# A change to a kernel

A Trainium2 kernel in raw Bass. Each change is traced through the code before it is run; then its result is given, and at the end why.

## The inputs

From the reference program:

~~~python
D_MODEL = 1024
BATCH = 1
SEQ = 1024
DEPTH = 1
DEC_BATCH = 8
DEC_SEQ = 8
PAST_LEN = 2048
PAGE_SIZE = 128
HEAD_DIM = 64
N_RWKV_HEADS = 8
RWKV_WIDTH = N_RWKV_HEADS * HEAD_DIM
N_Q_HEADS = 8
N_KV_HEADS = 2
GROUP = N_Q_HEADS // N_KV_HEADS
ATT_WIDTH = N_Q_HEADS * HEAD_DIM
KV_WIDTH = N_KV_HEADS * HEAD_DIM
MIX_WIDTH = RWKV_WIDTH + ATT_WIDTH
DECAY_LORA = 64
AAA_LORA = 64
GATE_LORA = 128
RWKV_COLS = 3 * RWKV_WIDTH + DECAY_LORA + AAA_LORA + GATE_LORA
IN_COLS = RWKV_COLS + ATT_WIDTH + 2 * KV_WIDTH
RWKV_SPLITS = (RWKV_WIDTH, 2 * RWKV_WIDTH, 3 * RWKV_WIDTH,
               3 * RWKV_WIDTH + DECAY_LORA, 3 * RWKV_WIDTH + DECAY_LORA + AAA_LORA)
WINDOW = 128
ROPE_THETA = 500000.0
ROPE_DIM = HEAD_DIM // 4
D_FF = 2816
N_ADA = 9
NORM_EPS = 1e-5
LNX_EPS = 64e-5
NEG_INF = -1e30
kernel_name = 'hymba_rwkv7_swa_sink_macaron_adaln_step'
~~~

The reference program's inputs, by name, type and shape:

~~~text
x_prompt: float32 [1, 1024, 1024]
x_sample: float32 [8, 8, 1024]
c_prompt: float32 [1, 1024]
c_sample: float32 [8, 1024]
state_wkv: float32 [1, 8, 8, 64, 64]
state_shift: float32 [1, 8, 1792]
cache_k: float32 [1, 8, 128, 2, 64]
cache_v: float32 [1, 8, 128, 2, 64]
w_ada: float32 [1, 1024, 9216]
b_ada: float32 [1, 9216]
norm_ffn1: float32 [1, 1024]
ffn1_w_gu: float32 [1, 1024, 5632]
ffn1_w_down: float32 [1, 2816, 1024]
norm_mix: float32 [1, 1024]
w_in: float32 [1, 1024, 2560]
mu_shift: float32 [1, 1792]
rwkv_w0: float32 [1, 512]
rwkv_w2: float32 [1, 64, 512]
rwkv_a0: float32 [1, 512]
rwkv_a2: float32 [1, 64, 512]
rwkv_g2: float32 [1, 128, 512]
rwkv_k_k: float32 [1, 512]
rwkv_k_a: float32 [1, 512]
rwkv_r_k: float32 [1, 8, 64]
ln_x_w: float32 [1, 512]
ln_x_b: float32 [1, 512]
attn_sinks: float32 [1, 8]
w_out: float32 [1, 1024, 1024]
norm_ffn2: float32 [1, 1024]
ffn2_w_gu: float32 [1, 1024, 5632]
ffn2_w_down: float32 [1, 2816, 1024]
norm_final: float32 [1024]
~~~

## The kernel

This version passes the check below. Parts that the changes do not touch are left out, as marked.

~~~python
from contextlib import ExitStack
import numpy as np
import concourse.bass as bass
from concourse import mybir
F32 = mybir.dt.float32
F32R = mybir.dt.float32r
ALU = mybir.AluOpType
ACT = mybir.ActivationFunctionType
AX = mybir.AxisListType
P = 128
D = 1024
KD = D // P
NP_TOK = 1024
NSEQ = 8
TSEQ = 8
NS_TOK = NSEQ * TSEQ
T = NP_TOK + NS_TOK
# ... lines 18 to 21 left out
PAIRS = RW // P
# ... lines 23 to 29 left out
NT = len(TILES)
# ... lines 31 to 33 left out
ROWS2 = [("mu_shift", UC), ("rwkv_w0", PAIRS), ("rwkv_a0", PAIRS), ("rwkv_k_k", PAIRS), ("rwkv_k_a", PAIRS),
         ("rwkv_r_k", PAIRS), ("ln_x_w", PAIRS), ("ln_x_b", PAIRS)]
def row_starts(rows):
    at, out = 0, {}
# ... lines 38 to 44 left out
KB = 1024
TB = T * 4
CONST_AT = BASE
X_AT = BASE + 17 * KB
HH_AT = X_AT + KD * TB
HL_AT = HH_AT + KD * TB
WT_AT = HL_AT + KD * TB
ACT_AT = WT_AT + 64 * KB
TMP_AT = ACT_AT + 4 * TB
# ... lines 54 to 60 left out
def make_constants():
# ... lines 62 to 64 left out
    out = {
# ... lines 66 to 69 left out
        "head_sum": blk * 1.0,
# ... lines 71 to 73 left out
    before, upto = lo[:, None] < lc[None, :], lo[:, None] <= lc[None, :]
# ... lines 75 to 79 left out
    out["lev1T"] = out["lev1"].T
# ... lines 81 to 97 left out
def scan_keep():
    keep = np.ones((P, T), np.float32)
# ... lines 100 to 102 left out
def rope_tables():
# ... lines 104 to 106 left out
    cos, sin = np.ones((P, T), np.float32), np.zeros((P, T), np.float32)
# ... lines 108 to 119 left out
class Core:
    def __init__(self, nc, dram, ctx):
# ... lines 122 to 140 left out
        self.x = self.at("x", X_AT, [P, KD, T])
        self.hh = self.at("hh", HH_AT, [P, KD, T], F32R)
        self.hl = self.at("hl", HL_AT, [P, KD, T], F32R)
        self.au = self.at("au", R1_AT + 2 * PAIRS * TB, [P, 10 + UC, T])
        self.aa, self.u = self.au[:, 0:PAIRS], self.au[:, 10:]
# ... lines 146 to 156 left out
        self.qkv = self.at("qkv", QKV_AT, [P, 6, T])
    def at(self, name, off, shape, dt=F32):
        assert off % 4 == 0 and off + 4 * int(np.prod(shape[1:])) <= END, name
        return self.nc.alloc_sbuf_tensor_at(name, shape, dt, offset=off)
    def c(self, name):
        a, n = CONST_COL[name]
        return self.const[:, a:a + n]
    def sem(self, name):
        sem = self.nc.alloc_semaphore(name)
# ... lines 166 to 173 left out
    def p2(self, name, i):
        return self.par2[:, AT2[name] + i:AT2[name] + i + 1]
# ... lines 176 to 179 left out
def over_tokens(ap):
    return ap.unsqueeze(2).broadcast_to([P, NSEQ, TSEQ])
class Ada:
# ... lines 183 to 209 left out
    def copy(self, dve, n):
        dve.wait_ge(self.used, 4 * n + 4)
        dve.tensor_copy(self.k.mod_rows[:], self.bank[:, 0:256]).then_inc(self.rows, 1)
    def add(self, dve, n, i, out):
        k = self.k
        at = slice(KD * i, KD * i + KD) if isinstance(i, int) else bass.ds(KD * i, KD)
        dve.wait_ge(self.turned, n + 1)
        dve.tensor_tensor(k.mods[:, at, :].rearrange("p (j h) s -> p j h s", h=2),
                          out.rearrange("p (h j s) -> p j h s", h=2, j=4)[:, :, :, 0:9],
                          k.par1[:, at].rearrange("p (j h) -> p j h", h=2).unsqueeze(3).broadcast_to([P, 4, 2, 9]),
                          ALU.add).then_inc(self.added, 1)
        dve.drain()
    def add_half(self, dve, half, out):
        k = self.k
        dve.wait_ge(self.turned, half + 1)
        for i in range(2):
            at = slice(KD * i + KD // 2 * half, KD * i + KD // 2 * half + KD // 2)
            ins = dve.tensor_tensor(k.mods[:, at, :].rearrange("p (j h) s -> p j h s", h=2),
                                    out.rearrange("p (h j s) -> p j h s", h=2, j=4)[:, 2 * i:2 * i + 2, :, 0:9],
                                    k.par1[:, at].rearrange("p (j h) -> p j h", h=2).unsqueeze(3).broadcast_to([P, 2, 2, 9]),
# ... lines 230 to 232 left out
def finish_mods(dve, k, i):
    mods = k.mods[:, KD * i:KD * i + KD, :]
    if i in NORM_OF:
        g = k.par1[:, AT1[NORM_OF[i]]:AT1[NORM_OF[i]] + KD].unsqueeze(2).broadcast_to([P, KD, 9])
# ... lines 237 to 240 left out
class Norm:
# ... lines 242 to 258 left out
    def squares(self, act, t, j, after=None):
# ... lines 260 to 341 left out
    def samples(self, dve):
        k, (a, n) = self.k, self.spans(NT - 1)
        ts4 = self.ts[:].rearrange("p c (s t) -> p c s t", t=TSEQ)
        def over(i):
            return k.mods[:, i * KD:(i + 1) * KD, 1:9].unsqueeze(3).broadcast_to([P, KD, NSEQ, TSEQ])
        dve.tensor_tensor(self.ts[:], k.x[:, :, NP_TOK:T],
                          self.bank[NT - 1][:, n:n + NS_TOK].unsqueeze(1).broadcast_to([P, KD, NS_TOK]), ALU.mult)
# ... lines 349 to 353 left out
        dve.tensor_copy(k.hh[:, :, NP_TOK:T], self.ts[:])
        dve.drain()
        dve.tensor_tensor(k.hl[:, :, NP_TOK:T], self.ts[:], k.hh[:, :, NP_TOK:T].bitcast(F32), ALU.subtract
# ... lines 357 to 392 left out
        ins = pe.matmul(out, wl, rh, start=False, stop=(n == last))
    return ins
def add_gated(dve, k, i_gate, c, tile, bank, scratch):
# ... lines 396 to 402 left out
    ins = dve.scalar_tensor_tensor(x[:, a:a + np_], bank[:, 0:np_], gate[:, 0:1], x[:, a:a + np_], ALU.mult, ALU.add)
    if np_ < n:
        ins = dve.tensor_tensor(per_seq(scratch), per_seq(bank[:, np_:n]), over_tokens(gate[:, 1:9]), ALU.mult)
        dve.drain()
        dve.tensor_tensor(x[:, NP_TOK:T], x[:, NP_TOK:T], scratch, ALU.add)
    return ins
class Inputs:
    NX = NP_TOK // P + 1
    def __init__(self, k, norm, ada):
        self.k, self.norm, self.ada, self.turned = k, norm, ada, k.psum[7][:, 256:512]
# ... lines 413 to 421 left out
    def tokens(self, j):
        return min(P, T - P * j)
# ... lines 424 to 431 left out
    def sync_second(self, sp):
        k, d, early = self.k, self.k.dram, sum(CONST_COL["spread"])
        for half in range(2):
            for q in range(4):
                self.ada.load_half(sp, half, q, 4 * half + q)
    def sync_third(self, sp):
# ... lines 438 to 440 left out
        for q in range(4):
            if q >= 2:
                sp.wait_ge(self.ada.used, 8 + q - 1)
            self.ada.load(sp, 2, q, 8 + q % 2)
# ... lines 445 to 449 left out
        for names, tile, at in ((ROWS1, self.rows1, AT1), (ROWS2, self.rows2, AT2)):
# ... lines 451 to 456 left out
    def pe(self, pe):
        k, norm, ada, ident = self.k, self.norm, self.ada, self.k.c("ident")
# ... lines 459 to 490 left out
        ada.turn(pe, 0, self.turned)
# ... lines 492 to 494 left out
    def half_product(self, pe, half, q):
        self.ada.product(pe, q, 4 * half + q, 2)
    def act(self, act):
        k, norm = self.k, self.norm
        def evac(j):
            n = self.tokens(j)
            act.wait_ge(self.x_turned, j + 1)
            act.copy(k.x[:, 0:4, P * j:P * j + n], k.psum[2 * (j % 2)][:, 0:4 * n].rearrange("p (c t) -> p c t", t=n)
# ... lines 503 to 521 left out
    def dve(self, dve):
        k, norm, ada = self.k, self.norm, self.ada
# ... lines 524 to 542 left out
    def dve_mods(self, dve, half):
        k = self.k
        self.ada.add_half(dve, half, self.turned)
        at = KD // 2 * half
        mods, g = k.mods[:, KD + at:KD + at + KD // 2, :], AT1[NORM_OF[1]] + at
        dve.scalar_tensor_tensor(mods, mods, 1.0, k.par1[:, g:g + KD // 2].unsqueeze(2).broadcast_to([P, KD // 2, 9]),
# ... lines 549 to 552 left out
class OutWeights:
    SPLITS = (43520, 24 * KB, 32 * KB, 51712)
    def __init__(self, k):
        self.w = k.dram["w_out"][0]
        self.first = k.at("w_out_first", X_AT + 18 * TB, [P, KD, P])
# ... lines 558 to 561 left out
        self.hi_done, self.lo_done = k.sem("w_out_hi_done"), k.sem("w_out_lo_done")
# ... lines 563 to 565 left out
        at = bass.ds(f, 1)
# ... lines 567 to 683 left out
def ffn(k, name, w_gu, w_down, i_shift):
# ... lines 685 to 687 left out
    FC = 2
    NGRP = D_FF // P // FC
    NU = FC * NT
# ... lines 691 to 697 left out
    a_hi = k.at(f"{name}_a_hi", ACT_AT, [P, FC, T], F32R)
    a_lo = k.at(f"{name}_a_lo", ACT_AT + 2 * TB, [P, FC, T], F32R)
# ... lines 700 to 710 left out
    if first:
        ada = Ada(k, "ada", [at + KD // 2 * TB * half + 8 * KB * s for half in range(2) for at in (HH_AT, HL_AT) for s in range(2)] + [WT_AT + KB * a for a in (40, 48)], 7)
        late = Ada(k, "late", [WT_AT + 40 * KB], 7)
        late_turned = k.psum[0][:, 0:256]
        inputs = Inputs(k, norm, ada)
        win = k.win = InWeights(k)
# ... lines 717 to 719 left out
        gate, gate_turned, gate_n = ada, inputs.turned, 2
# ... lines 721 to 727 left out
    with nc.Block() as block:
        @block.sync
        def _(sp):
# ... lines 731 to 745 left out
            else:
                for n in range(2, KD):
                    sp.wait_ge(wo.lo_done, n - 1)
# ... lines 749 to 785 left out
            if first:
                sp.wait_ge(up_lo_done, FC * NGRP)
                win.load(sp, 0, win.first[0])
                win.load(sp, 1, win.first[1])
# ... lines 790 to 792 left out
            else:
                sp.wait_ge(up_lo_done, FC * NGRP)
                sp.dma_start(outputs.weight[:], k.dram["norm_final"].rearrange("(o n) -> o n", o=1).broadcast_to([P, D])
# ... lines 796 to 798 left out
        def _(pool):
# ... lines 800 to 806 left out
            def out_low(n):
                pool.wait_ge(wo.hi_done, n + 1)
                pool.tensor_tensor(wo.lo[n % 4], wo.raw[n % 2][:], wo.hi[n % 4].bitcast(F32), ALU.subtract).then_inc(wo.lo_done, 1)
# ... lines 810 to 841 left out
            if first:
                win.low(pool, 0)
                mix.odd_lows(pool, 0)
                win.low(pool, 1)
# ... lines 846 to 849 left out
        def _(pe):
            def up(g, j, t, halves=(0, 1)):
                (a, n), u = TILES[t], NT * j + t
                for h in halves:
                    free, done = ((gate_free, gate_mm), (up_free, up_mm))[h]
                    pe.wait_ge(free, NU * g + u + 1)
# ... lines 856 to 858 left out
            def down(g, t, c, banks=4):
                a, n = TILES[t]
                if c == 0:
                    pe.wait_ge(act_done, NU * g + NT * (FC - 1) + t + 1)
# ... lines 863 to 868 left out
            def output_projection():
                for v, (n, t) in enumerate(OUT_ORDER):
                    a, w = TILES[t]
                    pe.wait_ge(wo.lo_done, n + 1)
# ... lines 873 to 918 left out
            def first_unit():
                first_chunks(0, (0,))
                pe.wait_ge(ada.added, 1)
# ... lines 922 to 928 left out
                ada.turn(pe, 1, inputs.turned)
# ... lines 930 to 959 left out
            def last_group():
# ... lines 961 to 966 left out
                if not first:
                    for c in range(KD):
                        down(g, 0, c)
                    pe.wait_ge(gate_free, NU * NGRP + 2)
                    pe.wait_ge(up_free, NU * NGRP + 2)
# ... lines 972 to 992 left out
                for n, out in enumerate((k.psum[0], k.psum[3])):
                    hi, lo = win.split_of(n)
                    pe.wait_ge(win.lo_done, n + 1)
                    three_passes(pe, out[:, 0:TW], [(hi[:, c], lo[:, c], k.hh[:, c, 0:TW], k.hl[:, c, 0:TW]) for c in range(KD)]
                                 ).then_inc(win.mm_done, 1)
# ... lines 998 to 1011 left out
        def _(act):
            def swish(g, u):
                n = TILES[u % NT][1]
                act.wait_ge(gate_mm, NU * g + u + 1)
                act.wait_ge(up_free, NU * g + u + 1)
# ... lines 1017 to 1027 left out
            else:
                act.dma_start(k.x[:, 4:8], k.dram["x_spill"][:, 4:8]).then_inc(k.x_back, 16)
                act.wait_ge(k.wkv_out, 16 * (2 * PAIRS + 1))
                for n in range(1, KD):
# ... lines 1032 to 1034 left out
                    act.copy(wo.hi[n % 4], wo.raw[n % 2][:]).then_inc(wo.hi_done, 1)
# ... lines 1036 to 1045 left out
            for u in range(1 if first else 0, NU):
                swish(0, u)
            with act.Fori(1, NGRP) as g:
                for u in range(NU):
# ... lines 1050 to 1063 left out
        def _(dve):
# ... lines 1065 to 1074 left out
            def gated(g, u):
                j, (a, n) = u // NT, TILES[u % NT]
                dve.wait_ge(gate_free, NU * g + u + 3)
                dve.wait_ge(up_mm, NU * g + u + 1)
# ... lines 1079 to 1089 left out
            def group(g, modulation=False):
                for u in range(NU):
                    gated(g, u)
                    if u % NT == NT - 1:
                        j = u // NT
                        up_head(j, FC * g + FC + j + 1, NU * g + NT * (j + 1))
                    if modulation and u == 4:
                        late.copy(dve, g)
# ... lines 1098 to 1102 left out
            def output_projection():
                dve.wait_ge(k.x_back, 32)
                for v, (n, t) in enumerate(OUT_ORDER):
                    if v == 20:
                        norm.inverse(dve, 0)
                    if v == 23:
                        gate.copy(dve, 0)
# ... lines 1110 to 1122 left out
            def first_group():
                for u in range(NU):
# ... lines 1125 to 1137 left out
            def last_group():
                g = NGRP - 1
                for u in range(NU):
# ... lines 1141 to 1157 left out
                win.high(dve, 0)
# ... lines 1159 to 1182 left out
                dve.tensor_tensor(k.x[:, :, NP_TOK:T], k.x[:, :, NP_TOK:T], last_scratch[:], ALU.add)
                dve.drain().then_inc(x_final, 2)
                win.high(dve, 1)
# ... lines 1186 to 1191 left out
            if first:
                up_head(0, 1, None)
                ada.copy(dve, 0)
# ... lines 1195 to 1197 left out
                ada.copy(dve, 1)
# ... lines 1199 to 1207 left out
                gate.copy(dve, gate_n)
# ... lines 1209 to 1217 left out
class InWeights:
    def __init__(self, k):
# ... lines 1220 to 1222 left out
        self.wkv = w[:, U_COLS + RW:].rearrange("(k p) (f n) -> p f k n", p=P, n=P)
        self.first = [k.at(f"w_in_first{j}", WT_AT + 4 * KB * j, [P, KD, P]) for j in range(2)]
        self.raw = [k.at(f"w_in_raw{j}", R2_AT + 4 * KB * j, [P, KD, P]) for j in range(2)]
        hi = [k.at(f"w_in_hi{j}", at, [P, KD, P], F32R) for j, at in enumerate((GATE_AT, GATE_AT + 8 * KB, WT_AT + 40 * KB))]
        lo = [k.at(f"w_in_lo{j}", at, [P, KD, P], F32R) for j, at in enumerate((GATE_AT + 4 * KB, GATE_AT + 12 * KB, WT_AT + 44 * KB))]
        self.hi, self.lo = hi, lo
        self.loaded = [k.sem(f"w_in_loaded{j}") for j in range(2)]
        self.hi_done, self.lo_done, self.mm_done = (k.sem(f"w_in_{n}_done") for n in ("hi", "lo", "mm"))
    def raw_of(self, n):
        return self.first[n] if n < 2 else self.raw[n % 2]
    def split_of(self, n):
        return (self.hi[2], self.lo[2]) if n == 0 else (self.hi[n % 2], self.lo[n % 2])
    def load(self, sp, n, raw):
        f, sem = WIN_ORDER[n], self.loaded[n % 2]
        if UC <= f < UC + 4:
            for h in range(2):
                sp.dma_start(raw[:, :, HD * h:HD * h + HD], self.wq[:, f - UC, :, h]).then_inc(sem, 16)
        else:
            sp.dma_start(raw[:], self.wu[:, f] if f < UC else self.wkv[:, f - UC - 4]).then_inc(sem, 32)
    def high(self, dve, n):
        dve.wait_ge(self.loaded[n % 2], 32 * (n // 2 + 1))
        dve.tensor_copy(self.split_of(n)[0][:], self.raw_of(n)[:]).then_inc(self.hi_done, 1)
    def low(self, pool, n):
        hi, lo = self.split_of(n)
        pool.wait_ge(self.hi_done, n + 1)
        pool.tensor_tensor(lo[:], self.raw_of(n)[:], hi[:].bitcast(F32), ALU.subtract).then_inc(self.lo_done, 1)
QKV_AT = X_AT
R1_AT = X_AT + 6 * TB
U_AT = WT_AT
R2_AT = U_AT + 60 * KB
GATE_AT = R2_AT + TB + 4 * RW + 4 * PAIRS * P
WIN_ORDER = [14, 15, 16, 17, 18, 19, 12, 13, 4, 5, 6, 7, 0, 1, 2, 3, 8, 9, 10, 11]
N_QKV = 6
U_SLOTS = NT * (len(WIN_ORDER) - N_QKV)
ATT_UNITS = [(b, cp) for b in range(NP_TOK // WINDOW) for cp in range(2)]
SAMPLE = 6
ATT_UNITS.insert(SAMPLE, (None, None))
NA = len(ATT_UNITS)
NK = WINDOW + TSEQ
UNITS = [(t, m) for t in range(len(UTILES)) for m in range(PAIRS)]
NU = len(UNITS)
def sums_to_rows(k, pe, bank, m, sq):
    for t, (a, n) in enumerate(UTILES):
        ins = pe.matmul(bank[32 * t:32 * t + 8, 0:n], k.c("to_rows")[:, 8 * m:8 * m + 8], sq[:, a:a + n],
                        start=(m == 0), stop=(m == PAIRS - 1))
    return ins
def row_to_heads(k, pe, out, m, t, rows):
    r, n = slice(32 * t, 32 * t + 8), UTILES[t][1]
    return pe.matmul(out[:, 0:n], k.c("from_rows")[r, P * m:P * m + P], rows[r, 0:n], start=True, stop=True)
def rows_to_heads(k, pe, banks, m, rows):
    for t in range(len(UTILES)):
        ins = row_to_heads(k, pe, banks[t], m, t, rows)
    return ins
def rwkv_keys(k, win, u_last, max_done, ss_done, t_done, o_done, kk_ready, last_done):
    d = k.dram
    C = float(np.exp(-0.5))
    k.bb = k.at("bb", R1_AT + PAIRS * TB, [P, PAIRS, T])
# ... lines 1280 to 1285 stand in the diff
        k.sem(f"pr_{n}") for n in ("lora_mm", "rates_done", "back_mm", "kk_done", "kf_done"))
    sum_done, exp_done, b_done, bonus_in, bonus_mm, bonus_done, scaled = (
        k.sem(f"pr_{n}") for n in ("sum_done", "exp_done", "b_done", "bonus_in", "bonus_mm", "bonus_done", "scaled"))
    rk_done = k.sem("pr_rk_done")
    KEEP_FROM = NP_TOK - TW_U
    KEEP0 = [0 if a < UTILES[-1][0] else a - KEEP_FROM for a, n in UTILES]
    NT_U = len(UTILES)
    def cut(tensor, m, t):
        a, n = UTILES[t]
        return tensor[:, m, a:a + n]
    def spans(t):
        a, n = UTILES[t]
        out = [(0, min(a + n, NP_TOK) - a, HD)]
        if a + n > NP_TOK:
            out.append((NP_TOK - a, n, TSEQ))
        return out
    def lora_bank(n):
        return k.psum[(0, 1, 5)[n % 3]]
    BACK_BANKS = (2, 3, 4, 6)
    BACK_AT = {1: (0, 1, 2), 2: (3, 4), 3: (5, 6, 7), 4: (8, 9), 5: (10, 11)}
    def back_bank(q):
        return k.psum[BACK_BANKS[q % len(BACK_BANKS)]]
    def inv_bank(i):
        return k.psum[2 + i % 2][:, 0:UTILES[UNITS[i][0]][1]]
    def prd_bank(i):
        return k.psum[4 if i % 2 == 0 else 7][:, 0:UTILES[UNITS[i][0]][1]]
    def bonus_bank(i):
        return k.psum[i % 2][:, 0:UTILES[UNITS[i][0]][1]]
    def sync_part(sp):
        for s in range(3, 8):
            sp.wait_ge(ada.used, s - 2)
            ada.load(sp, 6 + s // 4, s % 4, s % 3)
        sp.wait_ge(k.shift_out, 32)
    def tensor_part(pe, turn_last):
        def lora(i):
            t, m = UNITS[i]
            a, n = UTILES[t]
            for h, r in enumerate(HALVES):
                n_before = 2 * i + h
                if n_before >= 3:
                    pe.wait_ge(rates_done, n_before - 2)
                elif n_before == 2:
                    pe.wait_ge(ss_done, 1)
                else:
                    pe.wait_ge(u_last, U_SLOTS - 2 + n_before)
                pe.matmul(lora_bank(2 * i + h)[:, 0:n], w2a2[r, P * m:P * m + P], k.u[r, 12, a:a + n], start=True, stop=True
                          ).then_inc(lora_mm, 1)
        def modulation(n):
            if n:
                pe.wait_ge(ada.rows, n)
            else:
                pe.wait_ge(last_done, 1)
            for s in range(4 * n, 4 * n + 4):
                ada.product(pe, s % 4, s % 3, s // 3 + 1)
        def back(q):
            if q == 0:
                pe.wait_ge(u_last, U_SLOTS)
                pe.wait_ge(max_done, NA)
                pe.wait_ge(kk_ready, 1)
            elif q == 3:
                pe.wait_ge(t_done, 2 * NA)
            elif q >= len(BACK_BANKS):
                pe.wait_ge(kk_done, q + 1 - len(BACK_BANKS))
            m, t = divmod(q, NT_U)
            row_to_heads(k, pe, back_bank(q), m, t, k.kk_rows).then_inc(back_mm, 1)
        def bonus(i):
            t, m = UNITS[i]
            pe.wait_ge(bonus_in, i + 1)
            if i >= 2:
                pe.wait_ge(bonus_done, i - 1)
            pe.matmul(bonus_bank(i), head_rk[:, m], cut(k.bon, m, t), start=True, stop=True).then_inc(bonus_mm, 1)
        pe.wait_ge(k.lora_in, 32)
        for i in range(NU):
            lora(i)
            for q in BACK_AT.get(i, ()):
                back(q)
            if i == PAIRS + 3:
                pe.wait_ge(kk_done, NU)
                turn_last(pe)
        pe.wait_ge(rates_done, 2 * NU)
        modulation(0)
        pe.wait_ge(rk_done, 1)
        for i in range(NU):
# ... lines 1369 to 1376 stand in the diff
            t, m = UNITS[i]
            n = UTILES[t][1]
            act.wait_ge(lora_mm, 2 * i + 1)
            act.activation(cut(log_d, m, t), lora_bank(2 * i)[:, 0:n], ACT.Sigmoid, bias=k.p2("rwkv_w0", m)).then_inc(rates_done, 1)
            act.wait_ge(lora_mm, 2 * i + 2)
            act.activation(cut(k.bb, m, t), lora_bank(2 * i + 1)[:, 0:n], ACT.Sigmoid, bias=k.p2("rwkv_a0", m)
                           ).then_inc(rates_done, 1)
        def key_factors(t, pairs=range(PAIRS)):
            for m in pairs:
                act.wait_ge(rates_done, 2 * (PAIRS * t + m) + 2)
                act.activation(cut(k.bon, m, t), cut(k.bb, m, t), ACT.Identity, scale=k.p2("rwkv_k_a", m),
                               bias=k.one_ka[:, m:m + 1]).then_inc(kf_done, 1)
        def exps(i):
            t, m = UNITS[i]
            act.wait_ge(sum_done, NU if i == 1 else i + 1)
            if i >= 2:
                act.wait_ge(scaled, i - 1)
            else:
                act.wait_ge(kk_done, NU)
            act.activation(prd_bank(i), cut(log_d, m, t), ACT.Exp, scale=-C)
            act.activation(inv_bank(i), cut(log_d, m, t), ACT.Exp, scale=C).then_inc(exp_done, 1)
        def chunk_ends(t):
            a = UTILES[t][0]
            for at, (n0, n1, step) in zip((a // HD, NP_TOK // HD), spans(t)):
                act.activation(k.p_end[:, :, at:at + (n1 - n0) // step], log_d[:, :, a + n0 + step - 1:a + n1:step],
                               ACT.Exp, scale=-C)
        def first_columns(t):
            a = UTILES[t][0]
            act.wait_ge(b_done, PAIRS * (t + 1))
            for n0, n1, step in spans(t):
                starts = k.aa[:, :, a + n0:a + n1:step]
                act.activation(starts, starts, ACT.Copy, scale=-1.0)
        def bonus(i):
# ... lines 1410 to 1420 stand in the diff
            for m in range(PAIRS):
                i = PAIRS * t + m
                exps(i)
                if i >= 6:
                    bonus(i - 6)
            chunk_ends(t)
            first_columns(t)
            if t == 0:
                key_factors(2)
        for i in range(NU - 6, NU):
            bonus(i)
    def vector_part(dve):
        def keys(m):
            for t in range(NT_U):
                q = NT_U * m + t
                dve.wait_ge(back_mm, q + 1)
                dve.scalar_tensor_tensor(cut(k.aa, m, t), cut(k.u, 4 + m, t), k.p2("rwkv_k_k", m),
                                         back_bank(q)[:, 0:UTILES[t][1]], ALU.mult, ALU.mult).then_inc(kk_done, 1)
        def log_sum(i):
            t, m = UNITS[i]
            a, n = UTILES[t]
            dve.wait_ge(rates_done, 2 * i + 1)
            dve.tensor_tensor_scan(cut(log_d, m, t), k.psum[7][:, KEEP0[t]:KEEP0[t] + n], cut(log_d, m, t), 0.0, ALU.mult, ALU.add
                                   ).then_inc(sum_done, 1)
# ... lines 1445 to 1477 stand in the diff
                if n:
                    finish_mods(dve, k, 6 + n)
# ... lines 1480 to 1494 stand in the diff
def input_projection(k):
    d = k.dram
    win, norm = k.win, k.mix
    sq = [k.at(f"kk_sq{j}", X_AT + 6 * TB + TB * j, [P, T]) for j in range(2)]
    cos, sin = k.at("cos", X_AT + 6 * TB, [P, T]), k.at("sin", X_AT + 7 * TB, [P, T])
    prob = [k.at(f"prob{j}", X_AT + 6 * TB + 4096 * j, [P, 2, 2, 2 * WINDOW]) for j in range(2)]
    rot = [k.at(f"rot{j}", U_AT + (8 + j) * TB, [P, T]) for j in range(2)]
    probT = k.at("probT", U_AT + 10 * TB, [P, 2, 2, 2 * WINDOW])
    kc, k_old, v_cache, v_new = (k.at(n, U_AT + j * TB, [P, NSEQ, P]) for j, n in enumerate(("kc", "k_old", "v_cache", "v_new")))
    q_new = k.at("q_new", U_AT + 9 * TB, [P, NSEQ, 4 * TSEQ])
    k_new = k.at("k_new", U_AT + 9 * TB + 1024, [P, P])
    v_tok = k.at("v_tok", U_AT + 11 * TB, [P, NP_TOK // WINDOW, P])
    hi_done, lo_done, mm_done = win.hi_done, win.lo_done, win.mm_done
    q_free, u_free, evac_done, z_done = (k.sem(f"w_in_{n}") for n in ("q_free", "u_free", "evac_done", "z_done"))
    shift_in, prev_mm, prev_done, last_mm, last_done = (
        k.sem(f"sh_{n}") for n in ("shift_in", "prev_mm", "prev_done", "last_mm", "last_done"))
    sq_done, ss_mm, ss_done, root_done = (k.sem(f"kk_{n}") for n in ("sq_done", "ss_mm", "ss_done", "root_done"))
    k.shift_out, k.cache_out = k.sem("shift_out"), k.sem("cache_out")
    k.keep = k.at("keep", R2_AT, [P, T])
    k.w2a2 = k.at("w2a2", R2_AT + TB, [P, RW])
    k.gates = Ada(k, "gates", [GATE_AT, GATE_AT + 8 * KB, X_AT + 22 * TB], 6)
    k.lora_in, k.keep_in = k.sem("pr_lora_in"), k.sem("pr_keep_in")
    assert GATE_AT + 16 * KB <= KEPT_AT
    zeroed, tab_in, roped, sink_in, v_mm, v_done, rows_done, v_out = (
        k.sem(f"att_{n}") for n in ("zeroed", "tab_in", "roped", "sink_in", "v_mm", "v_done", "rows_done", "v_out"))
    cache_in, old_mm, old_done, new_mm, new_done, q_done, new_out = (
        k.sem(f"ats_{n}") for n in ("cache_in", "old_mm", "old_done", "new_mm", "new_done", "q_done", "new_out"))
    rot_in = [k.sem(f"rot_in{j}") for j in range(2)]
    s_mm, max_done, exp_done, norm_done, t_mm, t_done, o_mm, o_done = (
        k.sem(f"att_{n}") for n in ("s_mm", "max_done", "exp_done", "norm_done", "t_mm", "t_done", "o_mm", "o_done"))
    bank_s, bank_t, bank_o = k.psum[3:5], k.psum[5:7], k.psum[7]
    kk_ready = k.sem("kk_ready")
    keys = rwkv_keys(k, win, u_free, max_done, ss_done, t_done, o_done, kk_ready, last_done)
    keys_sync, keys_tensor, keys_scalar, keys_vector, keys_gpsimd = keys
    LAST = 2 * NA + 2
    NC = len(WIN_ORDER)
    NR = NSEQ * UC
    TAIL = NP_TOK - TILES[2][0]
    def at(n, t):
        return 2 * t + n + 1 if n < 2 else NT * n + t + 1
    def bank(n, t):
        return k.psum[3 + t] if n == 1 else k.psum[t]
    def slot(n, t):
        return NT * (n - N_QKV) + t
    def windows(b):
        return (1,) if b == 0 else (0, 1)
    def keys(b):
        return slice(WINDOW if b == 0 else 0, NK if b is None else 2 * WINDOW)
    def score_part(u, i):
        b, cp = ATT_UNITS[u]
        base = NK * i if b is None else 2 * WINDOW * i
        return slice(base + keys(b).start, base + keys(b).stop)
    def new(s):
        return slice(NP_TOK + TSEQ * s, NP_TOK + TSEQ * s + TSEQ)
    def rows(s):
        return slice(32 * (s % 4), 32 * (s % 4) + 32)
    def sinks(u):
        cp = ATT_UNITS[u][1]
        return k.sink_s if cp is None else k.sink_p[:, 4 * cp:4 * cp + 4]
    with k.nc.Block() as block:
        @block.sync
        def _(sp):
            sp.dma_start(k.shift_rows[0:NR, :], d["state_shift"][0].rearrange("s (c p) -> (s c) p", p=P)).then_inc(shift_in, 16)
            win.load(sp, 2, win.raw[0])
            sp.wait_ge(hi_done, 2)
            win.load(sp, 3, win.raw[1])
            norm.ready(sp, NT - 1)
            sp.wait_ge(k.spilled, 16 * NT)
            sp.wait_ge(lo_done, 2)
# ... lines 1564 to 1580 left out
            for n in range(4, NC):
                sp.wait_ge(lo_done, n - 1)
                win.load(sp, n, win.raw[n % 2])
# ... lines 1584 to 1600 left out
            sp.wait_ge(lo_done, NC)
# ... lines 1602 to 1616 left out
        def _(pool):
            norm.odd_lows(pool, 2)
            for n in range(2, NC):
                win.low(pool, n)
# ... lines 1621 to 1624 left out
                if n == N_QKV + 2:
                    pool.wait_ge(roped, 5)
                    pool.tensor_copy(q_new[:].rearrange("p s (c t) -> p s c t", t=TSEQ),
                                     k.qkv[:, 0:4, NP_TOK:T].rearrange("p c (s t) -> p s c t", t=TSEQ)).then_inc(q_done, 1)
            keys_gpsimd(pool)
        @block.tensor
        def _(pe):
            def product(n, t):
                (hi, lo), (a, width) = win.split_of(n), TILES[t]
# ... lines 1634 to 1643 left out
            def values_and_sinks():
# ... lines 1645 to 1659 left out
                pe.transpose(bank_o[0:NS_TOK, P:2 * P], k.qkv[:, 4, NP_TOK:T], k.c("ident"))
# ... lines 1661 to 1689 left out
                ins.then_inc(s_mm, 1)
            def turn_probs(u):
                b, cp = ATT_UNITS[u]
                pe.wait_ge(norm_done, u + 1)
                if u:
                    pe.wait_ge(t_done, 2 * u)
                else:
                    pe.wait_ge(new_done, 2)
                for w in windows(b):
                    part = slice(WINDOW * w, min(WINDOW * w + WINDOW, keys(b).stop))
                    for h in range(2):
                        for i in range(2):
                            at_ = P * (2 * h + i)
                            ins = pe.transpose(bank_t[w][0:part.stop - part.start, at_:at_ + P], prob[u % 2][:, i, h, part],
                                               k.c("ident"))
                ins.then_inc(t_mm, 1)
            def weighted(u):
                b, cp = ATT_UNITS[u]
                pe.wait_ge(t_done, 2 * u + 2)
                if u:
                    pe.wait_ge(o_done, u)
                else:
                    pe.wait_ge(rows_done, 1)
                if b is None:
                    for s in range(NSEQ):
                        for h, r in enumerate(HALVES):
                            out, seen = bank_o[r, 32 * s:32 * s + 32], slice(P * (s // 4) + 32 * (s % 4), P * (s // 4) + 32 * (s % 4) + 32)
                            pe.matmul(out, v_cache[:, s, r], probT[:, 0, h, seen], start=True, stop=False)
                            ins = pe.matmul(out, v_new[0:TSEQ, s, r], probT[0:TSEQ, 1, h, seen], start=False, stop=True)
                    ins.then_inc(o_mm, 1)
                    return
                ws = windows(b)
                for w in ws:
                    for h, r in enumerate(HALVES):
                        ins = pe.matmul(bank_o[r, 0:2 * WINDOW], v_tok[:, b - 1 + w, r], probT[:, w, h],
                                        start=(w == ws[0]), stop=(w == 1))
                ins.then_inc(o_mm, 1)
            def attention(s):
                if s == 0:
                    values_and_sinks()
                if s == 1:
                    new_values()
                u = (s - 1) // 2
                if s % 2 == 1:
                    if 1 <= u <= NA:
                        turn_probs(u - 1)
                    if u < NA:
                        scores(u)
                elif 1 <= u <= NA:
                    weighted(u - 1)
                if s in (LAST + 1, LAST + 2):
                    for m in range(2):
                        key_sums(2 * (s - LAST - 1) + m)
            def turn_last(pe):
                pe.wait_ge(z_done, UC)
                pe.wait_ge(t_done, 2 * NA)
                pe.transpose(bank_t[1][0:9 * UC, 0:P], k.last[:].rearrange("p s c -> p (s c)"), k.c("ident")).then_inc(last_mm, 1)
# ... lines 1747 to 1758 stand in the diff
                    product(n, t)
                    if n >= N_QKV:
                        attention(slot(n, t))
            keys_tensor(pe, turn_last)
        @block.scalar
        def _(act):
            def evac(n, t):
                f, (a, width) = WIN_ORDER[n], TILES[t]
                src = bank(n, t)
                act.wait_ge(mm_done, at(n, t))
                if f >= UC:
                    dst = k.qkv[:, f - UC, a:a + width]
                    if f < UC + 4:
                        act.activation(dst, src[:, 0:width], ACT.Identity, scale=HD ** -0.5).then_inc(q_free, 1)
                    else:
                        act.copy(dst, src[:, 0:width]).then_inc(q_free, 1)
                    return
                if f == 10 and t == 0:
                    act.wait_ge(o_mm, NA)
                if f == 3 and t == 0:
                    act.wait_ge(new_out, 16 * (NSEQ + 1))
                if f == 11 and t == 0:
                    act.wait_ge(v_out, 16)
                act.activation(k.u[:, f, a:a + width], src[:, 0:width], ACT.Identity, scale=k.one_mu[:, f:f + 1])
                if t < 2:
                    ins = act.copy(k.edge[:, f, t:t + 1], src[:, width - 1:width])
                else:
                    act.copy(k.last[:, 0, f:f + 1], src[:, TAIL - 1:TAIL])
                    ins = act.copy(k.last[:, 1:9, f], src[:, TAIL + TSEQ - 1:width:TSEQ])
                ins.then_inc(evac_done, 1)
            def key_square(m):
                if m >= 2:
                    act.wait_ge(ss_mm, m - 1)
                act.activation(sq[m % 2][:], k.u[:, 4 + m, :], ACT.Square, scale=k.p2("rwkv_k_k", m)).then_inc(sq_done, 1)
            def values_and_sinks():
                for g in range(2):
                    act.wait_ge(v_mm, g + 1)
                    act.copy(v_tok[:, 4 * g:4 * g + 4].rearrange("p b n -> p (b n)"), bank_t[g][:]).then_inc(v_done, 1)
                for g in range(2):
                    act.wait_ge(old_mm, g + 1)
                    act.copy(k_old[:, 4 * g:4 * g + 4].rearrange("p b n -> p (b n)"), bank_s[g][:]).then_inc(old_done, 1)
                act.wait_ge(v_mm, 3)
                for g in range(2):
                    act.copy(k.sink_s[:, 2 * g:2 * g + 2], bank_o[:, 264:266])
                act.copy(k_new[0:NS_TOK], bank_o[0:NS_TOK, P:2 * P])
                act.copy(k.sink_p.rearrange("p (c h) -> p c h", h=2),
                         bank_o[:, 256:264].rearrange("p (h c) -> p c h", h=2))
                act.copy(k.k_rows[:], bank_o[:, 0:P]).then_inc(rows_done, 1)
            def new_values():
                for g in range(2):
                    act.wait_ge(new_mm, g + 1)
                    act.copy(v_new[0:TSEQ, 4 * g:4 * g + 4].rearrange("p s n -> p (s n)"), bank_t[g][0:TSEQ, :]
                             ).then_inc(new_done, 1)
            def exps(u):
                b, j = ATT_UNITS[u][0], u % 2
                act.wait_ge(max_done, u + 1)
                act.activation(k.es[j], k.es[j], ACT.Exp)
# ... lines 1816 to 1819 left out
            def copy_turned(u):
# ... lines 1821 to 1824 left out
                for w in windows(b):
                    r = slice(0, TSEQ if b is None and w else P)
                    act.copy(probT[r, w].rearrange("p h n -> p (h n)"), bank_t[w][r, :]).then_inc(t_done, 1)
            def take_out(u):
                b, cp = ATT_UNITS[u]
                act.wait_ge(o_mm, u + 1)
                if b is None:
                    act.copy(k.qkv[:, 0:4, NP_TOK:T].rearrange("p c (s t) -> p c s t", t=TSEQ),
                             bank_o[:, 0:32 * NSEQ].rearrange("p (s c t) -> p c s t", s=NSEQ, c=4)).then_inc(o_done, 1)
                    return
                act.copy(k.qkv[:, 2 * cp:2 * cp + 2, WINDOW * b:WINDOW * b + WINDOW],
# ... lines 1836 to 1862 left out
            def copy_last(act):
                act.wait_ge(last_mm, 1)
                act.copy(k.last_rows[0:9 * UC, :], bank_t[1][0:9 * UC, 0:P]).then_inc(last_done, 1)
# ... lines 1866 to 1880 left out
        def _(dve):
            def head(n):
                if n >= 3:
                    dve.wait_ge(mm_done, at(n - 2, NT - 1))
                win.high(dve, n)
            def add_previous(n, t):
                f, (a, width) = WIN_ORDER[n], TILES[t]
                z, src, mu = k.u[:, f], bank(n, t), k.p2("mu_shift", f)
# ... lines 1889 to 1892 left out
                if t == 2:
                    zs = per_seq(z[:, NP_TOK:T])
# ... lines 1895 to 1897 left out
                if t == 2:
# ... lines 1899 to 1901 left out
                    dve.scalar_tensor_tensor(z[:, NP_TOK:T:TSEQ], k.prev[:, f:NR:UC], mu, z[:, NP_TOK:T:TSEQ],
# ... lines 1903 to 2030 left out
def rwkv_heads(k):
    d = k.dram
    region_b = X_AT + 22 * TB
    slots = [U_AT + j * TB for j in range(UC)]
# ... lines 2035 to 2038 left out
    rows_in = k.at("rows_in", X_AT + 18 * TB, [P, PAIRS, NSEQ, HD])
# ... lines 2040 to 2045 left out
    rows = k.at("gn_rows", X_AT + 4 * TB, [P, 384])
    g2 = k.at("g2", X_AT + 4 * TB + 1536, [P, RW])
    sq_s, k_end, b_end = (k.at(n, X_AT + 4 * TB + 1536 + KB * (2 + j), [P, PAIRS, HD]) for j, n in enumerate(("sq_s", "k_end", "b_end")))
# ... lines 2049 to 2072 left out
    def a_of(c):
        return chunk(k.aa, 0, c)
    def b_of(c):
        return chunk(k.bb, 0, c)
# ... lines 2077 to 2093 left out
    def sample(tensor):
        return tensor[:, 0:PAIRS, NP_TOK:T]
# ... lines 2096 to 2101 left out
    def per_pair(name):
        return k.par2[:, AT2[name]:AT2[name] + PAIRS].unsqueeze(2).broadcast_to([P, PAIRS, HD])
    with k.nc.Block() as block:
        @block.gpsimd
        def _(pool):
            pool.memset(state[:], 0.0).then_inc(state_zero, 1)
            pool.memset(rows[:], 1.0).then_inc(state_zero, 1)
            ends = k.p_end[:, :, NE:].unsqueeze(3).broadcast_to([P, PAIRS, NSEQ, TSEQ])
            for src, dst in ((4, k_end), (None, b_end)):
                x = sample(k.bb) if src is None else k.u[:, src:src + PAIRS, NP_TOK:T]
# ... lines 2112 to 2114 left out
            def folded(name):
                return k.c(f"{name}_folded").unsqueeze(1).broadcast_to([P, PAIRS, HD])
# ... lines 2117 to 2132 left out
            for s in range(NSEQ):
                at = slice(NP_TOK + TSEQ * s, NP_TOK + TSEQ * s + TSEQ)
                ins = pool.tensor_copy(a_pad[:, :, s, TSEQ * s:TSEQ * s + TSEQ], k.aa[:, :, at])
            ins.then_inc(pad_done, 1)
            for m in range(PAIRS):
                ins = pool.tensor_tensor(decays[:, m], k.c("ident_folded").unsqueeze(1).broadcast_to([P, NSEQ, HD]),
                                         k.p_end[:, m, NE:].unsqueeze(2).broadcast_to([P, NSEQ, HD]), ALU.mult)
# ... lines 2140 to 2154 left out
            pool.tensor_tensor(wo.lo[0][:], wo.first[:], wo.hi[0][:].bitcast(F32), ALU.subtract).then_inc(wo.lo_done, 1)
# ... lines 2156 to 2169 left out
        def _(pe):
            ident = k.c("ident")
            eye = k.c("ident_folded").unsqueeze(1).broadcast_to([P, PAIRS, HD])
# ... lines 2173 to 2349 left out
            def sample_back():
# ... lines 2351 to 2354 left out
                for m in range(PAIRS):
                    ins = pe.matmul(half(bank_smp, 0)[:, m], g2[:, P * m:P * m + P], k.u[:, 13, NP_TOK:T], start=True, stop=True)
# ... lines 2357 to 2467 left out
        def _(dve):
            def causal(c):
                name = "causal_s" if c == SAMPLE_CHUNK else "causal"
                return k.c(name).rearrange("p (g j) -> p g j", g=2).unsqueeze(2).broadcast_to([P, 2, PAIRS, HD])
            def folded(name):
                return k.c(f"{name}_folded").unsqueeze(1).broadcast_to([P, PAIRS, HD])
# ... lines 2474 to 2496 left out
            def new_state(c):
# ... lines 2498 to 2500 left out
                dve.tensor_tensor(state[:], state[:], k.p_end[:, :, c:c + 1].broadcast_to([P, PAIRS, HD]), ALU.mult
# ... lines 2502 to 2517 left out
            def scaled(i):
# ... lines 2519 to 2521 left out
                dve.scalar_tensor_tensor(o, o, k.p2("ln_x_w", m), work_bank(i)[:, 0:n], ALU.mult, ALU.mult).then_inc(f_scaled, 1)
# ... lines 2523 to 2527 left out
            def masked(tokens_major, out, done):
                for m in range(PAIRS):
                    ins = dve.tensor_tensor(out[:, m], tokens_major[:, m].unsqueeze(1).broadcast_to([P, NSEQ, HD]),
                                            k.c("seq_of").unsqueeze(2).broadcast_to([P, NSEQ, HD]), ALU.mult)
# ... lines 2532 to 2611 left out
        def _(act):
            def tok(st, c):
                act.wait_ge(st.pe, count(LOCAL_PE, c // 2, "tok"))
                act.copy(sets[c % 4].vk_tok[:], by_kind(st.bank[1])).then_inc(st.tok, 1)
            def seq_w(c):
                act.wait_ge(seq_pe, count(SEQ_PE, c, "w"))
                act.copy(w_new[:], w_ps).then_inc(seq_act, 1)
            def seq_u(c):
                act.wait_ge(seq_pe, count(SEQ_PE, c, "u"))
                act.copy(u_new[:], u_ps).then_inc(seq_act, 1)
            def seq_o(c):
                act.wait_ge(seq_pe, count(SEQ_PE, c, "o"))
                act.copy(r_of(c), o_ps).then_inc(seq_act, 1)
# ... lines 2625 to 2633 left out
            def high(i):
                act.wait_ge(f_out, i + 1)
                act.copy(tokens(k.hh, i), tokens(k.u, i)).then_inc(f_hi, 1)
            def state_in(m):
                act.wait_ge(s_turned, m + 1)
                act.copy(four_banks(s_state, m), k.psum[m % 2][:]).then_inc(s_state_in, 1)
            def state_out(m):
                act.wait_ge(s_back, m + 1)
                act.copy(four_banks(out_rows, m), k.psum[m % 2][:]).then_inc(s_back_done, 1)
            def high_part(c):
                act.copy(k.hh[:, 4 + c], k.qkv[:, c]).then_inc(att_hi, 1)
            for i in range(NI):
# ... lines 2646 to 2658 left out
                if NI - PAIRS <= i:
                    m = i - (NI - PAIRS)
                    act.wait_ge(bonus_full, m + 1)
                    act.activation(k.bon[:, m], k.bon[:, m], ACT.Identity, bias=k.p2("ln_x_b", m), scale=1.0).then_inc(bias_done, 1)
# ... lines 2663 to 2686 left out
            act.copy(w_new[:], w_ps).then_inc(s_w_new, 1)
# ... lines 2688 to 2690 left out
            act.copy(u_new[:], half(bank_w, 1)).then_inc(s_u_new, 1)
            act.wait_ge(s_o, 1)
            act.copy(r_of(SAMPLE_CHUNK), o_ps).then_inc(s_o_done, 1)
# ... lines 2694 to 2696 left out
            act.copy(wo.hi[0][:], wo.first[:]).then_inc(wo.hi_done, 1)
# ... lines 2698 to 2709 left out
            act.copy(sample(k.hh), sample(k.u)).then_inc(n_hi, 1)
# ... lines 2711 to 2713 left out
            act.copy(wkv_rows_t[:].rearrange("p g j -> p (g j)"), k.psum[1][0:HD, :]).then_inc(wkv_rows, 1)
# ... lines 2715 to 2746 left out
def kernel(**inputs):
# ... lines 2748 to 2759 left out
    dram["x_spill"] = nc.dram_tensor("x_spill", [P, KD, T], F32, kind="Internal").ap()
# ... lines 2761 to 2763 left out
~~~

## The check

Each version is built for the chip and then run in the instruction-level simulator with its race detector on. The run must end, and the outputs must be finite and agree with the reference within bounds. A version can fail by a data race, a semaphore race, a deadlock, NaN or inf, wrong values, a read of memory that it has not written, or a refusal by the build. The simulator fills memory that was never written with NaN and refuses most reads of bytes that still belong to an earlier tile. The race detector takes semaphore waits and drains, with what follows from them, as order. Queue order serves between TensorE's matmuls and transposes, except in the row-tile case below; on another engine it does not order a compute instruction's write after an earlier compute instruction's read, whatever the distance. It also counts as data races, when nothing orders them, two engines on one PSUM bank and 32-partition quadrant, reads included; two matmuls from different row tiles of one tiling mode into one bank and quadrant; and two Pool instructions in which different Q7 cores both read or both write the same 16 partitions, the cores being counted from each operand's start partition. A wait on an engine's compute instruction covers its earlier compute instructions. Most reads of SBUF or PSUM bytes last written under another tensor's name are refused, padding included.

## Change 1, to the kernel above

~~~diff
--- before.py
+++ after.py
@@ -1280,6 +1280,8 @@
     k.bon = k.at("bon", R1_AT, [P, PAIRS, T])
     log_d = k.at("log_d", R1_AT + 3 * PAIRS * TB, [P, PAIRS, T])
     keep, w2a2, ada = k.keep, k.w2a2, k.gates
+    B_TO_K = PAIRS + 10 + 4
+    b_and_k = k.at("b_and_k", R1_AT + PAIRS * TB, [P, B_TO_K + PAIRS, T])
     head_rk = k.at("head_rk", R2_AT + TB + 4 * RW, [P, PAIRS, P])
     turned = k.psum[5][:, 0:256]
     lora_mm, rates_done, back_mm, kk_done, kf_done = (
@@ -1369,8 +1371,9 @@
             bonus(i)
             if i == 1:
                 ada.turn(pe, 0, turned)
+            if i == 6:
                 modulation(1)
-            if i == 7:
+            if i == 9:
                 ada.turn(pe, 1, turned)
     def scalar_part(act, copy_last):
         def rates(i):
@@ -1410,11 +1413,10 @@
             t, m = UNITS[i]
             act.wait_ge(bonus_mm, i + 1)
             act.copy(cut(k.bon, m, t), bonus_bank(i)).then_inc(bonus_done, 1)
-        for i in range(PAIRS):
+        for i in range(NU):
             rates(i)
-        for i in range(PAIRS, NU):
-            rates(i)
-            key_factors(i // PAIRS - 1, (i % PAIRS,))
+            if 1 <= i <= 2 * PAIRS:
+                key_factors((i - 1) // PAIRS, ((i - 1) % PAIRS,))
             if i == PAIRS + 4:
                 copy_last(act)
         for t in range(NT_U):
@@ -1445,33 +1447,33 @@
         def scale(i):
             t, m = UNITS[i]
             a, n = UTILES[t]
-            b, kz, r = cut(k.bb, m, t), cut(k.u, 4 + m, t), cut(k.u, m, t)
+            r = cut(k.u, m, t)
             dve.wait_ge(exp_done, i + 1)
             dve.wait_ge(b_done, i + 1)
             for n0, n1, step in spans(t):
                 later = k.aa[:, m, a + n0:a + n1].rearrange("p (c j) -> p c j", j=step)[:, :, 1:]
                 dve.scalar_tensor_tensor(later, later, -1.0, prd_bank(i)[:, n0:n1].rearrange(
                     "p (c j) -> p c j", j=step)[:, :, 0:step - 1], ALU.mult, ALU.mult)
-            dve.tensor_tensor(b, b, inv_bank(i), ALU.mult)
             dve.wait_ge(bonus_in, i + 1)
-            dve.tensor_tensor(kz, kz, inv_bank(i), ALU.mult)
+            both = b_and_k[:, m:m + B_TO_K + 1:B_TO_K, a:a + n]
+            dve.tensor_tensor(both, both, inv_bank(i).unsqueeze(1).broadcast_to([P, 2, n]), ALU.mult)
             dve.tensor_tensor(r, r, prd_bank(i), ALU.mult).then_inc(scaled, 1)
         dve.wait_ge(k.keep_in, 16)
         dve.wait_ge(o_done, NA)
         dve.tensor_copy(k.psum[7][:, 0:T - KEEP_FROM], keep[:, KEEP_FROM:T])
+        dve.wait_ge(win.lo_done, len(WIN_ORDER))
+        for m in range(PAIRS):
+            ins = dve.tensor_scalar(head_rk[:, m], k.c("head_sum"), k.p2("rwkv_r_k", m), None, ALU.mult)
+        ins.then_inc(rk_done, 1)
         dve.drain()
         for m in range(PAIRS):
             keys(m)
         for i in range(NU):
             log_sum(i)
-        dve.wait_ge(win.lo_done, len(WIN_ORDER))
-        for m in range(PAIRS):
-            ins = dve.tensor_scalar(head_rk[:, m], k.c("head_sum"), k.p2("rwkv_r_k", m), None, ALU.mult)
-        ins.then_inc(rk_done, 1)
         for i in range(NU):
             scale(i)
-            if i in (2, 9):
-                ada.copy(dve, i // 9)
+            if i in (2, 10):
+                ada.copy(dve, i // 10)
             if i in (4, 11):
                 n = i // 11
                 ada.add(dve, n, 6 + n, turned)
@@ -1480,15 +1482,12 @@
     def gpsimd_part(pool):
         for t in range(NT_U):
             for m in range(PAIRS):
+                kz, b = cut(k.u, 4 + m, t), cut(k.bb, m, t)
                 pool.wait_ge(kk_done, NT_U * m + t + 1)
-                pool.wait_ge(rates_done, 2 * (PAIRS * t + m) + 2)
-                pool.wait_ge(kf_done, PAIRS * t + m + 1)
-                b = cut(k.bb, m, t)
-                pool.tensor_tensor(b, b, cut(k.aa, m, t), ALU.mult).then_inc(b_done, 1)
-            for m in range(PAIRS):
-                kz = cut(k.u, 4 + m, t)
                 pool.wait_ge(kf_done, PAIRS * t + m + 1)
                 pool.tensor_tensor(kz, kz, cut(k.bon, m, t), ALU.mult)
+                pool.wait_ge(rates_done, 2 * (PAIRS * t + m) + 2)
+                pool.tensor_tensor(b, b, cut(k.aa, m, t), ALU.mult).then_inc(b_done, 1)
                 pool.drain()
                 pool.tensor_tensor(cut(k.bon, m, t), cut(k.u, m, t), kz, ALU.mult).then_inc(bonus_in, 1)
     return sync_part, tensor_part, scalar_part, vector_part, gpsimd_part
@@ -1747,12 +1746,13 @@
             def previous():
                 pe.wait_ge(shift_in, 16)
                 pe.transpose(k.psum[7][:, 0:NR], k.shift_rows[0:NR, :], k.c("ident")[0:NR, 0:NR]).then_inc(prev_mm, 1)
-            previous()
             norm.spread(pe, 2)
             for t in range(1, NT):
                 norm.ready(pe, t)
                 for n in range(2):
                     product(n, t)
+                if t == 1:
+                    previous()
             for n in range(2, NC):
                 pe.wait_ge(lo_done, n + 1)
                 for t in range(NT):
~~~

### Trace

1. The hunks, in order.
 - `b_and_k`, shape [P, 22, T], is a new name at `R1_AT + PAIRS * TB`, with `B_TO_K` = 18.
 - PE `modulation(1)` moves from i=1 to i=6, and the second `ada.turn` from i=7 to i=9. They use bank 6, `turned` in bank 5, `ada.rows` and `ada.used`.
 - ACT `key_factors` writes `k.bon` earlier, from i=1 to i=8.
 - DVE `scale` merges two multiplies into one over `b_and_k`. The `head_rk` build moves ahead of `keys`, and the second `ada.copy` moves from i=9 to i=10.
 - Pool computes kz before b within each unit.
 - PE `previous()` moves behind the t=1 products and writes bank 7.

2. Addresses of the new view. `HH_AT` = X+8TB, `HL_AT` = X+16TB and `WT_AT` = X+24TB, so `U_AT` = X+24TB. `R1_AT` = X+6TB. `k.bb` starts at R1+4TB, which is index 0 of `b_and_k`. `au` starts at R1+8TB and its `u` part starts 10 columns later, at R1+18TB = U_AT. `u[4+m]` is therefore at R1+(22+m)TB, index 18+m of `b_and_k`. The slice `m:m+19:18` gives m and m+18. For m=0 that is 0 and 18, and for m=3 it is 3 and 21, inside 22 columns. The arithmetic is right and the view ends at U+8TB.

3. Operand legality of `dve.tensor_tensor(both, both, inv_bank(i)...)`. One input is in SBUF and one in PSUM, with a zero-step broadcast of 2. The Trainium skill allows VectorE at most one tensor input from PSUM, and here there is one. The outer step is 18*1088 = 19584 elements, along the same partition, and below the 32768 that the skill's SBUF page says overflows the step field. Dim 0 keeps 128 partitions. This closes.

4. Are the early `bon` writes safe over `prob` and `sq`? `bon` begins at X+6TB, where `prob` and `sq` lie. Trip i=1 on ACT follows `act.wait_ge(lora_mm, 4)`. PE issues `lora` after every `turn_probs`, `weighted` and key sum, and a wait on its instruction covers earlier ones. The PE readers are finished. `key_factors(0,(0,))` waits for `rates_done` 2, already passed by ACT itself. The last trips are i=8, giving (1, 3), and t=0 later giving units 8 to 11. `kf_done` still reaches 12, in unit order.

5. Pool order. Unit 0 waits `kk_done` 1, then `kf_done` 1, multiplies `kz`, waits `rates_done` 2, multiplies b and increments `b_done`, drains, and increments `bonus_in`. Unit 5 (t=1, m=1) waits `kk_done` 5 and `kf_done` 6. Unit 11 waits 12 and 12. `keys` reads u before `kk_done`, so the kz write is ordered. `scale(i)` waits for `b_done` and `bonus_in` at i+1 before touching either half, which closes a race against Pool. Pool's bonus product also reads kz before `bonus_in`.

6. `head_rk` placement. It lies at R2+6400 to R2+8448, under part of `raw[1]` (R2+4096 to R2+8192). The wait `win.lo_done` = 20 moves with it, and Pool issues all lows before `keys_gpsimd`. `w2a2` ends at R2+6400. `rk_done` still has one increment, and no cycle arises because DVE now waits only for Pool's projection work.

7. Can the moved modulation deadlock? PE `bonus(6)` needs `bonus_done` 5. ACT reaches `bonus(4)` after `exps(10)`, which needs `scaled` 9, from `scale(8)`. DVE then needs `exp_done` 11 for `scale(10)`, already issued by ACT. Its `copy(dve, 1)` waits for `used` 8, met by PE's `modulation(1)` after `bonus(6)`. PE `bonus(9)` needs `bonus_done` 8; ACT reaches `bonus(7)` after `exps(11)`, needing `scaled` 10. DVE's `add(1)` waits for `turned` 2, which PE gives after `bonus(9)` and copy(1). No cycle. Bank 6 is rewritten only after `ada.rows` 1, and `turned` is read by add(0) at i=4, before copy(1) on DVE.

8. `previous()` writes bank 7 after the products of t=1, which use banks 1 and 4. The consumer of `prev_mm` and the lines that free bank 7 are left out, so the printed lines neither open nor close a fault there.

9. Who writes the bytes of `both` before its first read, and under which name? ACT writes `cut(k.bb, m, t)` in `rates`, and Pool rewrites it with `pool.tensor_tensor(b, b, cut(k.aa, m, t), ...)`. Here `k.bb = k.at("bb", ...)` is a separate allocation from `"b_and_k"`. Pool writes `kz` through `k.u`, a slice of `"au"`. Nothing printed writes `b_and_k` before `scale(0)`.

10. Following i=0: t=0, m=0. After its waits, DVE reads columns 0 and 18 of `b_and_k` over the span of UTILES[0]. Column 0's bytes were last written under `bb` and column 18's under `au`. The check refuses most reads of bytes last written under another tensor's name. Matching addresses and complete semaphore ordering do not change the name. `aa` and `u` share the one `au` allocation and are sliced from it, whereas `b_and_k` is a fresh allocation laid over two others. Later reads of `k.bb` and `k.u`, such as `x = sample(k.bb)`, would meet the reverse mismatch.

11. Weighing. Ordering, counts, banks and operand forms of the printed hunks hold up. The read in `scale(0)` is met on every schedule, since its waits can all be satisfied. The only earlier unknown is the hidden consumer of bank 7. The expected first failure is a refusal of the `b_and_k` read, whose bytes still belong to `bb` and `au`.

Verdict before the run: it reads memory that it has not written, or goes out of bounds (chance of passing: 5 in 100).

### Result

The version read memory that it had not written, or went out of bounds.

~~~text
RuntimeError: Attempt to read data for sbuf tensor b_and_k_4238 (id: 120) accessed memory that's potentially conflicting with
  - au_60 (line 160, 
~~~

## Trying a fix

Steps 9 and 10 found it: the refused tensor `b_and_k_4238` (id 120) is the new name read in `scale(0)`, and the message's `au_60`, allocated at line 160, owns column 18. The printed message is cut before any mention of `bb`, column 0's writer.

~~~diff
--- before.py
+++ after.py
@@ -142,5 +142,6 @@
         self.hh = self.at("hh", HH_AT, [P, KD, T], F32R)
         self.hl = self.at("hl", HL_AT, [P, KD, T], F32R)
-        self.au = self.at("au", R1_AT + 2 * PAIRS * TB, [P, 10 + UC, T])
+        self.bau = self.at("bau", R1_AT + PAIRS * TB, [P, PAIRS + 10 + UC, T])
+        self.au = self.bau[:, PAIRS:]
         self.aa, self.u = self.au[:, 0:PAIRS], self.au[:, 10:]
         self.shift_rows = self.at("shift_rows", KEPT_AT, [P, P])
@@ -1277,10 +1278,10 @@
     d = k.dram
     C = float(np.exp(-0.5))
-    k.bb = k.at("bb", R1_AT + PAIRS * TB, [P, PAIRS, T])
+    k.bb = k.bau[:, 0:PAIRS]
     k.bon = k.at("bon", R1_AT, [P, PAIRS, T])
     log_d = k.at("log_d", R1_AT + 3 * PAIRS * TB, [P, PAIRS, T])
     keep, w2a2, ada = k.keep, k.w2a2, k.gates
     B_TO_K = PAIRS + 10 + 4
-    b_and_k = k.at("b_and_k", R1_AT + PAIRS * TB, [P, B_TO_K + PAIRS, T])
+    b_and_k = k.bau
     head_rk = k.at("head_rk", R2_AT + TB + 4 * RW, [P, PAIRS, P])
     turned = k.psum[5][:, 0:256]
~~~

One allocation now names `bb`, `aa` and `u`, so both columns of `both` and the later reads of `k.bb` and `k.u` match their writers. Addresses and the end stay the same. Risks are a left-out use of `k.au` or `k.bb` that needs a tensor rather than a slice, a check that also counts the skipped columns, where `log_d` lies, and a fault behind the moved `previous()`. These weigh less than the closed mismatch. Chance of passing: 77 in 100.

The patched version passed the check.

The run confirms that one allocation for all three parts is accepted, and that no left-out use of `k.au` or `k.bb` broke on a slice; the patched version was not run on a chip. Addresses, instructions and waits are those of the failing version, so the patch only quiets the naming check. It gives up no part of the change: the merged multiply stays. The hunks passed together and none was tested alone.

## Why change 1 failed

The rule is in the check's text: most reads of bytes last written under another tensor's name are refused. `k.at` makes a new named tensor at each call, so an equal address does not make an equal name.

Before the change, `scale` multiplied `b` through `k.bb` and `kz` through `k.u`, the names that their writers used.

Only the checker objects. The view hits the right bytes, and the waits on `b_done` and `bonus_in` order Pool's writes. The step stays inside the partition, and the Trainium skill's page "PSUM — Partial Sum Buffer" allows one PSUM input. Nothing was run on a chip.

The trace in hindsight. The trace reached the real cause. Steps 9 and 10 decided it, and both hold.

Step 8 rested on left-out lines for the consumer of `prev_mm`. The patched version keeps the moved `previous()`, the Pool reordering, the early `head_rk` and the shifted `modulation(1)`, and it also keeps the merged multiply of step 3. Its pass settles the doubts of steps 3 to 8 for the simulator only. The reverse mismatch that step 10 foresaw for `k.bb` and `k.u` goes too, since both are now slices of the tensor that `scale` writes.

To carry over. When a change reads existing bytes through a newly allocated tensor, as here to merge two operands into one strided view, check under which name each byte was last written; matching addresses and complete waits do not satisfy this check.
